# A change to a kernel

A Trainium2 kernel in raw Bass. Each change is traced through the code before it is run; then its result is given, and at the end why.

## The inputs

From the reference program:

~~~python
D_MODEL = 2048
BATCH = 1
SEQ = 256
DEPTH = 2
GRID_W = 64
CTX_LEN = 256
Q_BLOCK = 128
ROPE_THETA = 10000.0
EPS = 1e-6
ALPHA = (2 * DEPTH) ** 0.25
BETA = (8 * DEPTH) ** -0.25
N_EVEN = (DEPTH + 1) // 2
N_ODD = DEPTH // 2
CONV_WIDTH = D_MODEL // 2
CONV_SIZE = 3
MLA_HEADS = D_MODEL // 256
MLA_Q_RANK = 512
MLA_KV_RANK = 512
MLA_NOPE = 128
MLA_ROPE = 64
MLA_V = 128
MIX_EVEN = CONV_WIDTH + MLA_HEADS * MLA_V
EVEN_IN = 3 * CONV_WIDTH + MLA_Q_RANK + MLA_KV_RANK + MLA_ROPE + MIX_EVEN
GQA_HEAD_DIM = 128
GQA_HEADS = D_MODEL // GQA_HEAD_DIM
GQA_KV_HEADS = GQA_HEADS // 4
GQA_GROUP = GQA_HEADS // GQA_KV_HEADS
MIX_ODD = GQA_HEADS * GQA_HEAD_DIM
ODD_IN = MIX_ODD + 2 * GQA_KV_HEADS * GQA_HEAD_DIM + MIX_ODD
DEPTH_2 = 1
W_BRANCH = D_MODEL // 2
N_BRANCH = 3
NA_HEADS = 16
NA_HEAD_DIM = W_BRANCH // NA_HEADS
NA_WIN_H = 8
NA_WIN_W = 16
POOL_WINDOWS = (2, 4, 8, 16)
POOL_GROUPS = len(POOL_WINDOWS)
POOL_GROUP_DIM = W_BRANCH // POOL_GROUPS
RWKV_LORA = 64
def setup_inputs(seed=0):
    out = dict(first_inputs(seed))
    for name, value in second_inputs(seed + 1).items():
        if name != "x":
            out[name + "_2"] = value
    return out
def setup_inputs(seed=0):
    import zlib
    import numpy as np
    out = dict(_drawn_inputs(seed))
    spreads = {}
    factors = {'ctx': 8.0,
     'c_ctx': 4.717,
     'b_mod': 8.0,
     'a_q_norm': 8.0,
     'a_w_qb': 8.0,
     'a_kv_norm': 8.0,
     'a_w_kvb': 4.69,
     'c_w_in': 3.213,
     'c_q_norm': 8.0,
     'c_k_norm': 8.0,
     'c_w_out': 3.177,
     'norm_g_2': 3.87,
     'b_mod_2': 3.977,
     'na_rpb_2': 200.0,
     'pool_scale_2': 14.931,
     'rw_w2_2': 8.0,
     'rw_k_k_2': 128.843,
     'rw_k_a_2': 4.744,
     'rw_lnx_g_2': 64.0,
     'rw_lnx_b_2': 200.0}
    for name, (base, spread) in spreads.items():
        noise = np.random.default_rng([zlib.crc32(name.encode()), seed]).standard_normal(out[name].shape)
        drawn = base * np.exp(spread * noise) if base else spread * noise
        out[name] = jnp.asarray(drawn.astype(out[name].dtype))
    for name, factor in factors.items():
        out[name] = (out[name] * factor).astype(out[name].dtype)
    return out
~~~

## The kernel

This version passes the check below. Parts that the changes do not touch are left out, as marked.

~~~python
import math
from contextlib import ExitStack
import concourse.bass as bass
from concourse import mybir
F32 = mybir.dt.float32
ALU = mybir.AluOpType
ACT = mybir.ActivationFunctionType
AX = mybir.AxisListType.X
ds = bass.ds
P = 128
D = 2048
SEQ = 256
W = D // 2
# ... lines 14 to 20 left out
A_CONV, A_Q, A_KV, A_ROPE, A_GATE, A_END = 0, 3072, 3584, 4096, 4160, 6208
C_Q, C_K, C_V, C_GATE, C_END = 0, 2048, 2560, 3072, 5120
(H_NQ, H_NK, H_NV, H_NG, H_PU, H_PG, H_RR, H_RK, H_RV, H_RG, H_LORA, H_MERGE) = (
    [W * i for i in range(11)] + [10 * W + 128])
LAT, ALL4 = (0, 1), (0, 1, 2, 3)
# ... lines 26 to 34 left out
def seed(eng, *sems):
    for sem in sems:
        eng.sem_inc(sem, 1)
def wait(eng, sem, count):
    eng.wait_ge(sem, count + 1)
def gemm(nc, name, act_tile, KT, segments, kmap="kp", side=None):
# ... lines 41 to 43 left out
    with ExitStack() as st:
        wbuf = [st.enter_context(nc.sbuf_tensor(f"{name}_w{s}", [P, KT, NCH], F32)) for s in range(2)]
        stage = [st.enter_context(nc.sbuf_tensor(f"{name}_o{s}", [P, 4, NCH], F32)) for s in range(2)]
        ps = [st.enter_context(nc.psum_tensor(f"{name}_ps{s}", [P, 4, NCH], F32)) for s in range(2)]
# ... lines 48 to 50 left out
        stored = [nc.alloc_semaphore(f"{name}_stored{s}") for s in range(2)]
# ... lines 52 to 116 left out
def turn(nc, name, ident, tiles, width, out, norm=False, scale=None, shift=None):
    KT = width // P
# ... lines 119 to 121 left out
    with ExitStack() as st:
# ... lines 123 to 126 left out
        stat = st.enter_context(nc.sbuf_tensor(f"{name}_stat", [P, 4], F32))
        ps = [st.enter_context(nc.psum_tensor(f"{name}_ps{s}", [P, NCH], F32)) for s in range(4)]
        loaded = [nc.alloc_semaphore(f"{name}_loaded{s}") for s in range(2)]
        read_out = [nc.alloc_semaphore(f"{name}_read_out{s}") for s in range(2)]
        ready, turned, squared, rooted = [nc.alloc_semaphore(f"{name}_{s}")
# ... lines 132 to 134 left out
        for n, (tb, terms) in enumerate(tiles):
# ... lines 136 to 143 left out
        def evict(eng, n, tb, part):
            for b in range(part, NB, 2):
                eng.wait_ge(turned, NB * n + b + 1)
                for k in range(4 * b, min(KT, 4 * b + 4)):
# ... lines 148 to 151 left out
                    else:
                        last = eng.activation(out(k, tb), src, ACT.Identity,
                                              bias=shift(k, tb) if shift else 0.0,
                                              scale=scale(k, tb) if scale else 1.0)
# ... lines 156 to 163 left out
        def _(v):
            for n, tb, terms, s, loads, count in plan:
# ... lines 166 to 173 left out
                if norm:
# ... lines 175 to 178 left out
                    v.tensor_scalar(stat[:, 1:2], stat[:, 0:1], 1.0 / width, EPS,
                                    ALU.mult, ALU.add).then_inc(squared, 1)
                    v.wait_ge(rooted, n + 1)
# ... lines 182 to 185 left out
                v.sem_inc(ready, 1)
                evict(v, n, tb, 0)
        @block.scalar
        def _(act):
            for n, tb, terms, s, loads, count in plan:
                if norm:
                    act.wait_ge(squared, n + 1)
                    act.activation(stat[:, 2:3], stat[:, 1:2], ACT.Sqrt).then_inc(rooted, 1)
# ... lines 194 to 206 left out
def columns(nc, name, ident, jobs):
    with ExitStack() as st:
# ... lines 209 to 211 left out
        ps = [st.enter_context(nc.psum_tensor(f"{name}_ps{n}", [P, P], F32)) for n in range(len(jobs))]
        loaded, added, turned = [nc.alloc_semaphore(f"{name}_{s}")
# ... lines 214 to 225 left out
        def _(v):
# ... lines 227 to 231 left out
            v.sem_inc(added, 1)
# ... lines 233 to 236 left out
        def _(pe):
            pe.wait_ge(added, 1)
            for n in range(len(jobs)):
                pe.transpose(ps[n][:, :R[n]], a[n][:, :], ident[:R[n], :R[n]]).then_inc(turned, 1)
def add_and_norm(nc, name, tiles, gates, gain, bias, alpha, layer_norm):
    NG = len(gates)
    with ExitStack() as st:
        gate = st.enter_context(nc.sbuf_tensor(f"{name}_gate", [P, 2 * NG, D], F32))
        affine = st.enter_context(nc.sbuf_tensor(f"{name}_affine", [P, 2, D], F32))
        xb = [st.enter_context(nc.sbuf_tensor(f"{name}_x{s}", [P, D], F32)) for s in range(2)]
        yb = [st.enter_context(nc.sbuf_tensor(f"{name}_y{s}", [P, D], F32)) for s in range(2)]
        stat = st.enter_context(nc.sbuf_tensor(f"{name}_stat", [P, 8], F32))
        vec_loaded, squared, rooted, normed = [nc.alloc_semaphore(f"{name}_{s}")
                                               for s in ("vec_loaded", "squared", "rooted", "normed")]
        loaded = [nc.alloc_semaphore(f"{name}_loaded{s}") for s in range(2)]
        stored = [nc.alloc_semaphore(f"{name}_stored{s}") for s in range(2)]
        block = st.enter_context(nc.Block())
        rows = [r for pair in gates for r in pair]
# ... lines 255 to 265 left out
        def _(v):
# ... lines 267 to 270 left out
            for n, (x, y, dst, g) in enumerate(tiles):
                s = n % 2
                xt, yt = xb[s][:, :], yb[s][:, :]
# ... lines 274 to 285 left out
                v.tensor_scalar(stat[:, 3:4], stat[:, 2:3], 1.0 / D, EPS, ALU.mult, ALU.add).then_inc(squared, 1)
                v.wait_ge(rooted, n + 1)
# ... lines 288 to 295 left out
        def _(act):
            for n, (x, y, dst, g) in enumerate(tiles):
                act.wait_ge(squared, n + 1)
                act.activation(stat[:, 4:5], stat[:, 3:4], ACT.Sqrt).then_inc(rooted, 1)
# ... lines 300 to 303 left out
def rotate_heads(nc, name, items, cos_sin, gains=None):
# ... lines 305 to 307 left out
    with ExitStack() as st:
# ... lines 309 to 312 left out
        stat = st.enter_context(nc.sbuf_tensor(f"{name}_stat", [P, 4, hmax], F32))
        tables, squared, rooted, done = [nc.alloc_semaphore(f"{name}_{s}")
                                         for s in ("tables", "squared", "rooted", "done")]
        loaded = [nc.alloc_semaphore(f"{name}_loaded{s}") for s in range(2)]
        stored = [nc.alloc_semaphore(f"{name}_stored{s}") for s in range(2)]
# ... lines 318 to 327 left out
        def _(v):
            v.wait_ge(tables, 16 * n_tables)
            for n, (arr, H, _d, tb, gl) in enumerate(items):
# ... lines 331 to 333 left out
                if gains:
# ... lines 335 to 338 left out
                    v.tensor_scalar(stat[:, 1, :H], stat[:, 0, :H], 1.0 / d, EPS, ALU.mult, ALU.add).then_inc(squared, 1)
                    v.wait_ge(rooted, n + 1)
# ... lines 341 to 361 left out
                v.sem_inc(done, 1)
        @block.scalar
        def _(act):
            for n, (arr, H, _d, tb, gl) in enumerate(items):
                if gains:
                    act.wait_ge(squared, n + 1)
                    act.activation(stat[:, 2, :H], stat[:, 1, :H], ACT.Sqrt).then_inc(rooted, 1)
# ... lines 369 to 372 left out
def attention(nc, name, ident, loops, heads, q_tiles, parts, q_src, k_src, v_src, dv, out,
              scale, shared_k=False, bias=None, mask=None, key_tiles=None):
    UN = 4
# ... lines 376 to 386 left out
    with ExitStack() as st:
# ... lines 388 to 398 left out
        stat = sb("stat", [P, 4, UN])
        ps = [st.enter_context(nc.psum_tensor(f"{name}_ps{b}", [P, NCH], F32)) for b in range(8)]
        (qk_loaded, v_loaded, bias_loaded, mask_loaded, transposed, t_copied, scored, maxed, exped, p_turned,
         p_copied, summed, scaled, stored) = [nc.alloc_semaphore(f"{name}_{s}") for s in (
# ... lines 403 to 437 left out
        def _(pe):
            def body(o, i, it):
                wait(pe, qk_loaded, it * n_qk + n_qk)
                wait(pe, p_copied, it * UN)
                pe.sem_inc(fence, 1)
# ... lines 443 to 512 left out
        def _(act):
            def body(o, i, it):
                wait(act, p_turned, it * UN)
                wait(act, scaled, it * UN)
                for u in range(UN):
                    n = P * len(key_tiles[u % q_tiles])
                    wait(act, maxed, it * UN + (u + 1))
                    act.activation(prob[u][:, :n], ps[u][:, :n], ACT.Exp, bias=stat[:, 1, u:u + 1],
                                   scale=1.0 if bias else scale, accum_out=stat[:, 2, u:u + 1]).then_inc(exped, 1)
# ... lines 522 to 528 left out
        def _(pool):
            def body(o, i, it):
# ... lines 531 to 534 left out
                pool.sem_inc(out_free, 1)
            bodies(pool, body)
def short_conv(nc, name, proj, conv_w, out):
    def make(st):
# ... lines 539 to 542 left out
        taps_loaded, done = [nc.alloc_semaphore(f"{name}_{s}") for s in ("taps_loaded", "done")]
        loaded = [nc.alloc_semaphore(f"{name}_loaded{s}") for s in range(2)]
        stored = [nc.alloc_semaphore(f"{name}_stored{s}") for s in range(2)]
# ... lines 546 to 577 left out
def partial_mods(nc, name, cond, jobs):
    pairs = 3 * D // NCH // 2
    def make(st):
        wbuf = [st.enter_context(nc.sbuf_tensor(f"{name}_w{s}", [P, KD, NCH], F32)) for s in range(2)]
        acc = [st.enter_context(nc.sbuf_tensor(f"{name}_acc{s}", [P, 2, NCH], F32)) for s in range(2)]
        loaded, ready, acc_stored, acc_free = [[nc.alloc_semaphore(f"{name}_{n}{s}") for s in range(2)]
                                               for n in ("loaded", "ready", "acc_stored", "acc_free")]
        def gpsimd_program(pool):
# ... lines 586 to 589 left out
            for j, (w, cset, out) in enumerate(jobs):
                def body(i, more):
                    for s in range(2):
# ... lines 593 to 598 left out
                        pool.sem_inc(acc_free[s], 1)
# ... lines 600 to 604 left out
        def vector_program(v):
            for j, (w, cset, out) in enumerate(jobs):
                with v.Fori(0, pairs) as i:
                    for s in range(2):
# ... lines 609 to 618 left out
                        v.sem_inc(ready[s], 1)
        return vector_program, gpsimd_program
    return make
def sum_mods(nc, name, jobs):
    NC = 3 * D // NCH
    with ExitStack() as st:
# ... lines 625 to 627 left out
        ps = [st.enter_context(nc.psum_tensor(f"{name}_ps{b}", [1, NCH], F32)) for b in range(8)]
        made, summed, copied = [nc.alloc_semaphore(f"{name}_{s}") for s in ("made", "summed", "copied")]
        loaded, stored = [[nc.alloc_semaphore(f"{name}_{n}{s}") for s in range(2)] for n in ("loaded", "stored")]
# ... lines 631 to 664 left out
def pooling(nc, name, proj, mix, pool_w, pool_scale, out):
    G, GD = 4, W // 4
    with ExitStack() as st:
        u = st.enter_context(nc.sbuf_tensor(f"{name}_u", [P, 2, W], F32))
        mx = st.enter_context(nc.sbuf_tensor(f"{name}_mix", [P, G, 2, SEQ], F32))
        pw = st.enter_context(nc.sbuf_tensor(f"{name}_w", [P, G, 2, GD], F32))
        sc = st.enter_context(nc.sbuf_tensor(f"{name}_scale", [P, W], F32))
        diff = st.enter_context(nc.sbuf_tensor(f"{name}_diff", [P, G, 2, SEQ], F32))
        y = st.enter_context(nc.sbuf_tensor(f"{name}_y", [P, 2, W], F32))
        ps = [st.enter_context(nc.psum_tensor(f"{name}_ps{b}", [P, 2, GD], F32)) for b in range(G)]
        py = [st.enter_context(nc.psum_tensor(f"{name}_py{b}", [P, 2, GD], F32)) for b in range(G)]
        loaded, pooled, copied, mapped, scaled, stored = [
            nc.alloc_semaphore(f"{name}_{s}") for s in ("loaded", "pooled", "copied", "mapped", "scaled", "stored")]
        block = st.enter_context(nc.Block())
        @block.sync
        def _(sp):
            all_dma(sp, [(u[:, t, :], proj[padded_row(t):padded_row(t) + P, H_PU:H_PG]) for t in range(2)]
# ... lines 682 to 715 left out
NH, HD = 16, 64
F_A, F_B, F_K, F_BH, F_KH, F_WC, F_V, F_R = range(8)
def rwkv_features(nc, name, ident, proj, I, C, rw, spare):
    feat, bonus = rw["feat"], rw["bonus"]
    with ExitStack() as st:
        def sb(n, shape):
            return st.enter_context(nc.sbuf_tensor(f"{name}_{n}", shape, F32))
        vec = sb("vec", [P, 10, W])
        lora_w = sb("lora_w", [P, 2, W])
        sums = sb("sums", [P, 2, 4, P])
        z = [sb(f"z{j}", [P, 3, W]) for j in range(3)]
        lora, lora_t = sb("lora", [P, P]), sb("lora_t", [P, P])
        kk, gate_w, gate_a, kd_sum = sb("kk", [P, W]), sb("gate_w", [P, W]), sb("gate_a", [P, W]), sb("kd_sum", [P, W])
        ex = sb("ex", [P, 4, W])
        outs = [sb("o", [P, 7, W])[:, :, :], spare[:, :7 * W].rearrange("p (f c) -> p f c", f=7)]
        stat = sb("stat", [P, 4, NH])
        ps = [st.enter_context(nc.psum_tensor(f"{name}_ps{b}", [P, W], F32)) for b in range(4)]
        (vec_loaded, loaded, lora_turned, lora_ready, squared, rooted, pre_done, pre_biased, gates_ready,
         sums_done, exps_ready, feats_done, stored) = [nc.alloc_semaphore(f"{name}_{s}") for s in (
             "vec_loaded", "loaded", "lora_turned", "lora_ready", "squared", "rooted", "pre_done", "pre_biased",
             "gates_ready", "sums_done", "exps_ready", "feats_done", "stored")]
        block = st.enter_context(nc.Block())
        vecs = [I["rw_mu_2"][0, 0], I["rw_mu_2"][0, 1], I["rw_mu_2"][0, 2], I["rw_k_k_2"][0], I["rw_k_a_2"][0],
                I["rw_w0_2"][0, 0], I["rw_w0_2"][0, 1], I["rw_a0_2"][0, 0], I["rw_a0_2"][0, 1],
                I["rw_r_k_2"][0].rearrange("h d -> (h d)")]
# ... lines 741 to 748 left out
        def n_stored_before(step):
            return n_stored((step - 1) // 2, (step - 1) % 2) if step >= 1 else 0
        @block.sync
        def _(sp):
            for n in range(4):
                r = padded_row(n)
                sp.wait_ge(feats_done, 2 * n)
                sp.wait_ge(stored, n_stored(n, 0))
                zs = [(z[j][:, q, :], proj[r + off:r + off + P, c:c + W])
                      for j, c in ((0, H_RR), (1, H_RK), (2, H_RV)) if j > 0 or n < 2
                      for q, off in enumerate((0, -1, 1))]
                all_dma(sp, zs + [(lora[:, :], proj[r:r + P, H_LORA:H_MERGE])], loaded)
                if n == 0:
                    all_dma(sp, [(vec[:, j, :], a.partition_broadcast(P)) for j, a in enumerate(vecs)]
                            + [(lora_w[0:64, d, :], I["rw_w2_2"][0, d]) for d in range(2)]
                            + [(lora_w[64:128, d, :], I["rw_a2_2"][0, d]) for d in range(2)]
                            + [(sums[:, :, :, :], C["sums"].rearrange("d w s t -> s d w t"))], vec_loaded)
# ... lines 766 to 774 stand in the diff
                    v.tensor_tensor(z[j][:, 1, :], z[j][:, 1, :], z[j][:, 2, :], ALU.add)
                    v.drain()
                    v.scalar_tensor_tensor(z[j][:, 1, :], z[j][:, 1, :], 0.5, z[j][:, 0, :], ALU.mult, ALU.subtract)
                    v.drain()
                    v.tensor_tensor(z[j][:, 1, :], z[j][:, 1, :], vec[:, j, :], ALU.mult)
                    v.drain()
                    v.tensor_tensor(z[j][:, 0, :], z[j][:, 0, :], z[j][:, 1, :], ALU.add)
                    v.drain()
                r, k, vv = z[0][:, 0, :], z[1][:, 0, :], z[2][:, 0, :]
                v.tensor_tensor(kk[:, :], k, vec[:, 3, :], ALU.mult)
                v.drain()
                v.tensor_tensor(z[1][:, 1, :], kk[:, :], kk[:, :], ALU.mult)
                v.drain()
                v.tensor_reduce(stat[:, 0, :], z[1][:, 1, :].rearrange("p (h c) -> p h c", h=NH), AX,
                                ALU.add).then_inc(squared, 1)
                v.wait_ge(rooted, n + 1)
                v.tensor_scalar(stat[:, 2, :], stat[:, 1, :], 1e-12, None, ALU.max)
                v.drain()
                v.reciprocal(stat[:, 3, :], stat[:, 2, :])
                v.drain()
                kk3 = kk[:, :].rearrange("p (h c) -> p h c", h=NH)
# ... lines 796 to 806 stand in the diff
                    v.tensor_tensor(ka, kk[:, :], gate_a[:, :], ALU.mult)
                    v.drain()
                    v.tensor_tensor(kd, kd, k, ALU.mult)
                    v.drain()
                    v.tensor_tensor(kd, kd, k, ALU.add)
                    v.drain()
                    if lat and d == 0:
                        v.tensor_copy(kd_sum[:, :], kd)
                    elif lat:
                        v.tensor_tensor(kd_sum[:, :], kd_sum[:, :], kd, ALU.add)
                    v.wait_ge(exps_ready, step + 1)
                    v.wait_ge(stored, n_stored_before(step))
                    o = outs[step % 2]
# ... lines 820 to 825 stand in the diff
                        v.tensor_tensor(o[:, 6, :], r, ex[:, 1, :], ALU.mult)
                    if lat and d == 1:
                        t = z[0][:, 1, :]
                        v.drain()
                        v.tensor_tensor(t, kd_sum[:, :], r, ALU.mult)
                        v.drain()
                        v.tensor_tensor(t, t, vec[:, 9, :], ALU.mult)
                        v.drain()
                        v.tensor_reduce(stat[:, 0, :], t.rearrange("p (h c) -> p h c", h=NH), AX, ALU.add)
                        v.drain()
                        v.tensor_tensor(t.rearrange("p (h c) -> p h c", h=NH), vv.rearrange("p (h c) -> p h c", h=NH),
                                        stat[:, 0, :].unsqueeze(2).broadcast_to([P, NH, HD]), ALU.mult)
                    v.drain()
                    v.sem_inc(feats_done, 1)
        @block.tensor
        def _(pe):
            pe.wait_ge(vec_loaded, n_vec)
            for n in range(4):
                pe.wait_ge(loaded, n_loaded(n))
                pe.wait_ge(exps_ready, 2 * n)
                pe.transpose(ps[2][:, 0:P], lora[:, :], ident).then_inc(lora_turned, 1)
                pe.wait_ge(lora_ready, n + 1)
                for d in range(2):
                    step = 2 * n + d
                    pe.wait_ge(exps_ready, step)
# ... lines 851 to 854 left out
                    mm.then_inc(pre_done, 1)
                    pe.wait_ge(gates_ready, step + 1)
                    for q, bank in enumerate((2, 3, 0, 1)):
                        for c in range(2):
                            mm = pe.matmul(ps[bank][:, c * NCH:(c + 1) * NCH], sums[:, d, q, :],
                                           gate_w[:, c * NCH:(c + 1) * NCH], start=True, stop=True)
                    mm.then_inc(sums_done, 1)
        @block.scalar
        def _(act):
            for n in range(4):
                act.wait_ge(lora_turned, n + 1)
                act.activation(lora_t[0:64, :], ps[2][0:64, 0:P], ACT.Tanh)
# ... lines 867 to 874 stand in the diff
                    act.activation(gate_w[:, :], gate_w[:, :], ACT.Sigmoid)
# ... lines 876 to 881 stand in the diff
                    o = outs[step % 2]
                    act.activation(ex[:, 0, :], ps[2][:, :], ACT.Exp)
                    act.activation(ex[:, 1, :], ps[3][:, :], ACT.Exp)
                    act.activation(ex[:, 2, :], ps[3][:, :], ACT.Exp, scale=-1.0)
                    act.activation(ex[:, 3, :], ps[0][:, :], ACT.Exp)
                    act.activation(o[:, F_WC, :], ps[1][:, :], ACT.Exp)
                    act.drain()
                    act.sem_inc(exps_ready, 1)
        @block.gpsimd
        def _(pool):
            for n in range(4):
                rows = slice(n * P, (n + 1) * P)
                for d in range(2):
                    pool.wait_ge(feats_done, 2 * n + d + 1)
                    o = outs[d]
                    jobs = [(feat[d, f, rows, :], o[:, f, :]) for f in range(6)] + [(feat[d, F_V, rows, :], z[2][:, 0, :])]
                    if n < 2:
                        jobs.append((feat[d, F_R, rows, :], o[:, 6, :]))
                        if d == 1:
                            jobs.append((bonus[rows, :], z[0][:, 1, :]))
                    all_dma(pool, jobs, stored)
            pool.wait_ge(stored, n_stored(4, 0))
def rwkv_scan(nc, name, ident, C, rw):
    feat, scan = rw["feat"], rw["scan"]
    GW = HG * HD
    with ExitStack() as st:
# ... lines 908 to 920 left out
        ps = [[st.enter_context(nc.psum_tensor(f"{name}_ps{d}{b}", [P, HG, P], F32)) for b in range(4)] for d in range(2)]
        tables = nc.alloc_semaphore(f"{name}_tables")
        fences = [nc.alloc_semaphore(f"{name}_fence{n}") for n in range(2)]
        raw_loaded = [[nc.alloc_semaphore(f"{name}_raw_loaded{d}{s}") for s in range(2)] for d in range(2)]
        pe_done, dve_done, act_done, pool_done, y_stored, y_free = [
            [nc.alloc_semaphore(f"{name}_{s}{d}") for d in range(2)]
# ... lines 927 to 947 left out
        def _(sp):
# ... lines 949 to 953 left out
            with sp.Fori(0, NH // HG) as g:
                for s, (tf, tr, lat) in enumerate(steps):
                    for d in range(2):
                        if s < 2:
                            wait(sp, pe_done[d], g * total["pe"])
                            sp.sem_inc(fences[1], 1)
                            wait(sp, pool_done[d], g * total["pool"])
                        else:
                            after(sp, d, "pe", g, s - 2, "chain2")
                            sp.sem_inc(fences[1], 1)
                            after(sp, d, "pool", g, s - 2, "dg")
                        sp.sem_inc(fences[1], 1)
# ... lines 966 to 973 left out
        def _(pe):
# ... lines 975 to 977 left out
            def turned(d, g, s, lat):
# ... lines 979 to 985 left out
                for j, f in enumerate((F_A, F_B, F_K, F_R)[:4 if lat else 3]):
                    for p in range(2):
                        mm = pe.transpose(ps[d][j // 2][:, 2 * (j % 2) + p, :], raw[s % 2][d][:, f, p * P:(p + 1) * P], ident)
# ... lines 989 to 1038 left out
            def outer(d, g, s, lat):
                after(pe, d, "act", g, s, "tz")
                pe.sem_inc(fences[0], 1)
# ... lines 1042 to 1057 left out
            def chain(i):
                def f(d, g, s, lat):
                    after(pe, d, "dve", g, s, "pm" if i == 0 else "m1")
                    pe.sem_inc(fences[0], 1)
# ... lines 1062 to 1091 left out
        def _(v):
# ... lines 1093 to 1096 left out
            def at_(d, g, s, lat):
# ... lines 1098 to 1104 left out
                v.sem_inc(dve_done[d], 1)
            def ak(d, g, s, lat):
# ... lines 1107 to 1111 left out
                v.sem_inc(dve_done[d], 1)
            def rbt_(d, g, s, lat):
# ... lines 1114 to 1117 left out
                v.sem_inc(dve_done[d], 1)
            def level(k):
                def f(d, g, s, lat):
# ... lines 1121 to 1125 left out
                    v.sem_inc(dve_done[d], 1)
                return f
            def pm_(d, g, s, lat):
                after(v, d, "pe", g, s, "outer")
                after(v, d, "pool", g, s, "dg")
                v.tensor_tensor(pm[d][:, :, :], ps[d][1][:, :, :HD], dg[d][:, :, :], ALU.add).then_inc(dve_done[d], 1)
            def m_(i):
                def f(d, g, s, lat):
# ... lines 1134 to 1138 left out
                    v.tensor_tensor(m[d][b, :, :], ps[d][0][b, :, i * HD:(i + 1) * HD], m0[d][b, :, :],
                                    ALU.add).then_inc(dve_done[d], 1)
# ... lines 1141 to 1154 left out
        def _(act):
            def copies(name_of_product, pairs):
                def f(d, g, s, lat):
# ... lines 1158 to 1161 left out
                    act.sem_inc(act_done[d], 1)
# ... lines 1163 to 1182 left out
        def _(pool):
            wait(pool, tables, 32)
            eye = ident.unsqueeze(1).broadcast_to([P, HG, P])
            with pool.Fori(0, NH // HG) as g:
                for s, (tf, tr, lat) in enumerate(steps):
                    for d in range(2):
                        after(pool, d, "dve", g, s, "at")
                        pool.tensor_tensor(tm[d][:, :, :], tm[d][:, :, :], eye, ALU.add)
                        pool.tensor_tensor(tmt[d][:, :, :], tmt[d][:, :, :], eye, ALU.add).then_inc(pool_done[d], 1)
# ... lines 1192 to 1200 left out
                    if lat:
# ... lines 1202 to 1206 left out
                        for d in range(2):
                            pool.wait_ge(y_stored[d], g * 32 + 16 * (s - 1))
                            pool.sem_inc(y_free[d], 1)
def rwkv_readout(nc, name, rw, I, out):
    with ExitStack() as st:
        def sb(n, shape):
            return [st.enter_context(nc.sbuf_tensor(f"{name}_{n}{s}", shape, F32)) for s in range(2)]
        y, y2, bo, stat = sb("y", [P, W]), sb("y2", [P, W]), sb("bonus", [P, W]), sb("stat", [P, 5, NH])
        affine = st.enter_context(nc.sbuf_tensor(f"{name}_affine", [P, 2, W], F32))
        loaded, squared, rooted, done, stored = [nc.alloc_semaphore(f"{name}_{s}") for s in (
# ... lines 1217 to 1230 left out
        def _(v):
            v.wait_ge(loaded, 16 * 8)
            for t in range(2):
# ... lines 1234 to 1237 left out
                v.tensor_reduce(s[:, 0, :], y3, AX, ALU.add)
# ... lines 1239 to 1245 left out
                v.tensor_reduce(s[:, 0, :], z3, AX, ALU.add)
                v.drain()
                v.tensor_scalar(s[:, 2, :], s[:, 0, :], 1.0 / HD, LNX_EPS, ALU.mult, ALU.add).then_inc(squared, 1)
                v.wait_ge(rooted, t + 1)
# ... lines 1250 to 1255 left out
                v.tensor_tensor(yt, yt, affine[:, 1, :], ALU.add)
                v.drain()
                v.tensor_tensor(yt, yt, bo[t][:, :], ALU.add).then_inc(done, 1)
        @block.scalar
        def _(act):
            for t in range(2):
                act.wait_ge(squared, t + 1)
                act.activation(stat[t][:, 3, :], stat[t][:, 2, :], ACT.Sqrt).then_inc(rooted, 1)
# ... lines 1264 to 1267 left out
def build(nc, I, C, result, kind="Internal", upto=99):
    def dram(name, shape):
        return nc.dram_tensor(name, shape, F32, kind=kind).ap()
    mods = dram("s_mods", (3, 2, 3 * D))
    parts = dram("s_parts", (2, 2, P, 3 * D))
    proj_a = dram("s_proj_a", (2 * (SEQ + 2), A_END))
    q_a = dram("s_q_a", (2 * SEQ, 8 * 192))
    kv_a = dram("s_kv_a", (2 * SEQ, 8 * 256))
# ... lines 1276 to 1282 left out
    proj_h = dram("s_proj_h", (2 * (SEQ + 2), H_MERGE))
    merge = dram("s_merge", (SEQ, 3 * D))
    mix_h = dram("s_mix_h", (3, SEQ, W))
    branch = dram("s_branch", (3, SEQ, D))
    y_h = dram("s_y_h", (SEQ, D))
    rw = {"feat": dram("s_feat", (2, 8, 2 * SEQ, W)), "scan": dram("s_scan", (2, SEQ, W)),
          "bonus": dram("s_bonus", (SEQ, W))}
    def rows(a, tb):
        return a[tb * P:(tb + 1) * P, :]
    def prow(a, tb):
        return a[padded_row(tb):padded_row(tb) + P, :]
    mark = nc.snapshot_sems()
    with ExitStack() as st:
        ident_t = st.enter_context(nc.sbuf_tensor("ident", [P, P], F32))
        turned = st.enter_context(nc.sbuf_tensor("turned", [P, KD * 4 * P], F32))
        cond = st.enter_context(nc.sbuf_tensor("cond", [P, 2, KD, 2], F32))
        cols = [st.enter_context(nc.sbuf_tensor(f"cols{l}", [P, 96], F32)) for l in range(3)]
        norm_cols = st.enter_context(nc.sbuf_tensor("norm_cols", [P, 24], F32))
        ident = ident_t[:, :]
        def xt(T, base=0):
            def view(k, tb):
                a = base + k * T + (tb % (T // P)) * P
                return turned[:, a:a + P]
            return view
        with ExitStack() as s2:
            raw = s2.enter_context(nc.sbuf_tensor("cond_raw", [P, 2, 2, KD], F32))
            zero = s2.enter_context(nc.sbuf_tensor("zero", [4, 4096], F32))
            loaded, zeroed, stored = [nc.alloc_semaphore(n) for n in ("cond_loaded", "zeroed", "zeros_stored")]
            block = s2.enter_context(nc.Block())
            @block.sync
            def _(sp):
                vecs = [I["c"][0, :], I["c_ctx"], I["c_2"][0, :], I["c_ctx_2"]]
                all_dma(sp, [(raw[:, j // 2, j % 2, :], c.rearrange("(p k) -> p k", p=P)) for j, c in enumerate(vecs)]
                        + [(ident, C["ident"])], loaded)
                sp.wait_ge(zeroed, 1)
                gap = SEQ + 1
                n = all_dma(sp, [(proj_a[r:r + 1, 0:3072], zero[0:1, 0:3072]) for r in (0, gap, gap + 1, 2 * gap + 1)]
                            + [(proj_h[r:r + 1, H_RR:H_RG], zero[0:1, 0:3072]) for r in (0, gap, gap + 1, 2 * gap + 1)],
# ... lines 1321 to 1329 left out
        gemm(nc, "mods", lambda k, tb: cond[:, tb, k, :], KD,
             [(w, (l // 2,), None, lambda tb, l=l: mods[l])
              for l, w in enumerate((I["w_mod"][0],))], kmap="pk")
        def vrows(v):
            return v.rearrange("(r p) -> r p", p=P)
        biases = (I["b_mod"][0], I["b_mod"][1], I["b_mod_2"][0])
        columns(nc, "cols", ident,
                [([vrows(mods[l, 0]), vrows(mods[l, 1])], [vrows(biases[l])] * 2, cols[l][:, :]) for l in range(1)]
                + [([vrows(I["a_q_norm"][0]), vrows(I["a_kv_norm"][0]), vrows(I["norm_g_2"][0])], None,
                    norm_cols[:, :])])
        def one_plus_scale(layers):
            with ExitStack() as s2:
                block = s2.enter_context(nc.Block())
                @block.vector
                def _(v):
                    for l in layers:
                        for c in range(2):
                            sc = cols[l][:, c * 48 + KD:c * 48 + 2 * KD]
                            v.tensor_scalar(sc, sc, 1.0, None, ALU.add)
                            if l == 2:
                                v.drain()
                                v.tensor_tensor(sc, sc, norm_cols[:, 8:24], ALU.mult)
# ... lines 1352 to 1357 left out
        ctx_x, lat_x = I["ctx"][0], I["x"][0]
        def src0(tb):
            return rows(lat_x, tb) if tb < 2 else rows(ctx_x, tb - 2)
        turn(nc, "in_a", ident, [(tb, [(src0(tb), None)]) for tb in ALL4], D, xt(512), scale=col(0, 1), shift=col(0, 0))
        w = I["a_w_in"][0]
        gemm(nc, "gemm_a", xt(512), KD,
             [(w[:, a:b], ALL4, f, lambda tb, a=a, b=b: prow(proj_a, tb)[:, a:b])
              for a, b, f in ((A_Q, A_ROPE, None), (A_CONV, A_Q, None), (A_ROPE, A_GATE, None),
                              (A_GATE, A_END, ACT.Silu))],
             side=partial_mods(nc, "pmods", cond, [(I["w_mod"][1], 0, parts[0]), (I["w_mod_2"][0], 1, parts[1])]))
        sum_mods(nc, "smods", [(parts[l - 1, c], mods[l, c:c + 1, :]) for l in (1, 2) for c in range(2)])
        mark = clear_semaphores(nc, mark)
        columns(nc, "cols_later", ident,
                [([vrows(mods[l, 0]), vrows(mods[l, 1])], [vrows(biases[l])] * 2, cols[l][:, :]) for l in (1, 2)])
        one_plus_scale((1, 2))
# ... lines 1373 to 1386 stand in the diff
        rotate_heads(nc, "rope_a",
                     [(q_heads[tb * P:(tb + 1) * P, :, 128:192], 8, 64, tb, None) for tb in LAT]
                     + [(prow(proj_a, tb)[:, A_ROPE:A_GATE].unsqueeze(1), 1, 64, tb, None) for tb in LAT],
                     (C["rope64"][0], C["rope64"][1]))
        def tiled(a):
            return a.rearrange("(t p) c -> p t c", p=P)
        def k_src_a(o, i, h, p):
            if p == 0:
                return [(0, tiled(kv_a[:, ds(i * 256, 128)]))]
            return [(2 * s, tiled(proj_a[s * (SEQ + 2) + 1:s * (SEQ + 2) + 1 + SEQ, A_ROPE:A_GATE])) for s in range(2)]
        attention(nc, "att_a", ident, (1, 8), 1, 4, (128, 64),
                  lambda o, i, h, p: [(0, tiled(q_a[:, ds(i * 192 + 128 * p, (128, 64)[p])]))],
                  k_src_a, lambda o, i, h: [(0, tiled(kv_a[:, ds(i * 256 + 128, 128)]))], 128,
                  lambda o, i, h, t: mix_a[t * P:(t + 1) * P, ds(i * 128 + W, 128)],
                  192 ** -0.5, key_tiles=[ALL4, ALL4, (2, 3), (2, 3)])
        if upto < 2:
            return
        turn(nc, "mix_a", ident, [(tb, [(rows(mix_a, tb), prow(proj_a, tb)[:, A_GATE:A_END])]) for tb in ALL4], D, xt(512))
        gemm(nc, "gemm_ao", xt(512), KD, [(I["a_w_out"][0], ALL4, None, lambda tb: rows(y_a, tb))])
        add_and_norm(nc, "norm_a", [(src0(tb), rows(y_a, tb), rows(x_a, tb), tb // 2) for tb in ALL4],
                     [(mods[0, c, 2 * D:], I["b_mod"][0, 2 * D:]) for c in range(2)],
                     I["ln_g"][0], I["ln_b"][0], ALPHA, True)
# ... lines 1409 to 1411 left out
        turn(nc, "in_c", ident, [(tb, [(rows(x_a, tb), None)]) for tb in ALL4], D, xt(512), scale=col(1, 1), shift=col(1, 0))
        w = I["c_w_in"][0]
        gemm(nc, "gemm_c", xt(512), KD,
             [(w[:, a:b], tbs, f, lambda tb, a=a, b=b: rows(proj_c, tb)[:, a:b])
              for a, b, tbs, f in ((C_K, C_GATE, ALL4, None), (C_Q, C_K, LAT, None), (C_GATE, C_END, LAT, ACT.Silu))])
        rotate_heads(nc, "rope_c",
                     [(rows(proj_c, tb)[:, C_Q:C_V].rearrange("t (h c) -> t h c", h=20), 20, 128, tb,
                       [(0, 16, 0), (16, 20, 1)]) for tb in LAT]
                     + [(rows(proj_c, tb)[:, C_K:C_V].rearrange("t (h c) -> t h c", h=4), 4, 128, None,
                         [(0, 4, 1)]) for tb in (2, 3)],
                     (C["rope128"][0], C["rope128"][1]), [I["c_q_norm"][0], I["c_k_norm"][0]])
        attention(nc, "att_c", ident, (4, 2), 2, 2, (128,),
# ... lines 1424 to 1428 left out
        turn(nc, "mix_c", ident, [(tb, [(rows(mix_c, tb), rows(proj_c, tb)[:, C_GATE:C_END])]) for tb in LAT], D, xt(256))
        gemm(nc, "gemm_co", xt(256), KD, [(I["c_w_out"][0], LAT, None, lambda tb: rows(y_c, tb))])
        add_and_norm(nc, "norm_c", [(rows(x_a, tb), rows(y_c, tb), rows(x_c, tb), 0) for tb in LAT],
                     [(mods[1, 0, 2 * D:], I["b_mod"][1, 2 * D:])], I["ln_g"][1], I["ln_b"][1], ALPHA, True)
# ... lines 1433 to 1435 left out
        def src2(tb):
            return rows(x_c, tb) if tb < 2 else rows(I["ctx_2"][0], tb - 2)
        turn(nc, "in_h", ident, [(tb, [(src2(tb), None)]) for tb in ALL4], D, xt(512), norm=True,
             scale=col(2, 1), shift=col(2, 0))
        w = I["w_in_2"][0]
        gemm(nc, "gemm_h", xt(512), KD,
             [(w[:, a:b], tbs, f, lambda tb, a=a, b=b: prow(proj_h, tb)[:, a:b]) for a, b, tbs, f in (
                 (H_NQ, H_NK, LAT, None), (H_NK, H_NG, ALL4, None), (H_NG, H_PU, LAT, ACT.Silu),
                 (H_PU, H_PG, LAT, None), (H_PG, H_RR, LAT, ACT.Silu), (H_RR, H_RK, LAT, None),
                 (H_RK, H_RG, ALL4, None), (H_RG, H_LORA, LAT, ACT.Silu), (H_LORA, H_MERGE, ALL4, None))]
             + [(w[:, H_MERGE:], LAT, ACT.Sigmoid, lambda tb: rows(merge, tb))])
        if upto < 5:
            return
        def seg_tiled(c0, n):
            return [(2 * s, tiled(proj_h[s * (SEQ + 2) + 1:s * (SEQ + 2) + 1 + SEQ, ds(c0, n)])) for s in range(2)]
        attention(nc, "att_h", ident, (1, 8), 2, 2, (64,),
# ... lines 1452 to 1454 left out
                  lambda o, i, h, t: mix_h[0, t * P:(t + 1) * P, ds(i * 128 + h * 64, 64)],
                  64 ** -0.5, bias=lambda o, i, h: C["na_bias"][ds(i * 2 + h, 1)].rearrange("a (t p) k -> p (a t) k", p=P),
                  mask=C["na_mask"])
        mark = clear_semaphores(nc, mark)
        pooling(nc, "pool", proj_h, C["pool_mix"], I["pool_w_2"][0], I["pool_scale_2"][0], mix_h[1])
        if upto < 6:
            return
        rwkv_features(nc, "feat", ident, proj_h, I, C, rw, turned)
        if upto < 7:
            return
        rwkv_scan(nc, "scan", ident, C, rw)
        rwkv_readout(nc, "readout", rw, I, mix_h[2])
# ... lines 1467 to 1478 stand in the diff
        add_and_norm(nc, "norm_h", [(rows(x_c, tb), rows(y_h, tb), rows(result[0], tb), 0) for tb in LAT],
                     [(mods[2, 0, 2 * D:], I["b_mod_2"][0, 2 * D:])], I["final_g_2"], None, 1.0, False)
_INS = ["x", "c", "ctx", "c_ctx", "w_mod", "b_mod", "ln_g", "ln_b", "a_w_in", "a_conv_w", "a_q_norm", "a_w_qb",
        "a_kv_norm", "a_w_kvb", "a_w_out", "c_w_in", "c_q_norm", "c_k_norm", "c_w_out", "c_2", "ctx_2", "c_ctx_2",
        "norm_g_2", "w_mod_2", "b_mod_2", "w_in_2", "pool_w_2", "pool_scale_2", "rw_mu_2", "rw_w0_2",
        "rw_w2_2", "rw_a0_2", "rw_a2_2", "rw_k_k_2", "rw_k_a_2", "rw_r_k_2", "rw_lnx_g_2", "rw_lnx_b_2",
        "w_branch_2", "w_out_2", "final_g_2"]
def constants(np):
    f = np.float32
    C = {"ident": np.eye(P, dtype=f)}
    t = np.arange(SEQ)
    pos = (np.floor(t / 64).astype(f), (t % 64).astype(f))
# ... lines 1491 to 1512 left out
    before, upto = i[:, None] < i[None, :], i[:, None] <= i[None, :]
# ... lines 1514 to 1526 left out
def kernel(**inputs):
# ... lines 1528 to 1531 left out
    arrays, I, C = {}, {}, {}
    for name in _INS:
        arrays[f"in_{name}"] = np.ascontiguousarray(inputs[name])
        I[name] = nc.dram_tensor(f"in_{name}", arrays[f"in_{name}"].shape, F32, kind="ExternalInput").ap()
# ... lines 1536 to 1542 left out
    for name, a in made.items():
        arrays[f"const_{name}"] = a
        C[name] = nc.dram_tensor(f"const_{name}", a.shape, F32, kind="ExternalInput").ap()
    result = nc.dram_tensor("out_0", (1, SEQ, D), F32, kind="ExternalOutput").ap()
    build(nc, I, C, result)
    r = _run(nc, [arrays], core_ids=[0])
    return r.results[0]["out_0"]
~~~

## The check

Each version is built for the chip and then run in the instruction-level simulator with its race detector on. The run must end, and the outputs must be finite and agree with the reference within bounds. A version can fail by a data race, a semaphore race, a deadlock, NaN or inf, wrong values, a read of memory that it has not written, or a refusal by the build. The simulator fills memory that was never written with NaN and refuses most reads of bytes that still belong to an earlier tile.

## Change 1, to the kernel above

~~~diff
--- before.py
+++ after.py
@@ -766,9 +766,17 @@
         @block.vector
         def _(v):
             v.wait_ge(vec_loaded, n_vec)
+            def add_biases(step):
+                d = step % 2
+                v.wait_ge(pre_done, step + 1)
+                v.tensor_tensor(gate_w[:, :], ps[0][:, :], vec[:, 5 + d, :], ALU.add)
+                v.tensor_tensor(gate_a[:, :], ps[1][:, :], vec[:, 7 + d, :], ALU.add)
+                v.drain()
+                v.sem_inc(pre_biased, 1)
             for n in range(4):
                 v.wait_ge(loaded, n_loaded(n))
                 lat = n < 2
+                add_biases(2 * n)
                 for j in range(3):
                     if j == 0 and not lat:
                         continue
@@ -796,11 +804,6 @@
                 v.tensor_tensor(kk3, kk3, stat[:, 3, :].unsqueeze(2).broadcast_to([P, NH, HD]), ALU.mult)
                 for d in range(2):
                     step = 2 * n + d
-                    v.wait_ge(pre_done, step + 1)
-                    v.tensor_tensor(gate_w[:, :], ps[0][:, :], vec[:, 5 + d, :], ALU.add)
-                    v.tensor_tensor(gate_a[:, :], ps[1][:, :], vec[:, 7 + d, :], ALU.add)
-                    v.drain()
-                    v.sem_inc(pre_biased, 1)
                     v.wait_ge(gates_ready, step + 1)
                     ka, kd = z[1][:, 1, :], z[1][:, 2, :]
                     v.scalar_tensor_tensor(kd, gate_a[:, :], 1.0, vec[:, 4, :], ALU.subtract, ALU.mult)
@@ -820,6 +823,8 @@
                     v.scalar_tensor_tensor(o[:, F_A, :], kk[:, :], -1.0, ex[:, 0, :], ALU.mult, ALU.mult)
                     v.tensor_tensor(o[:, F_B, :], ka, ex[:, 2, :], ALU.mult)
                     v.tensor_tensor(o[:, F_K, :], kd, ex[:, 2, :], ALU.mult)
+                    if d == 0:
+                        add_biases(step + 1)
                     v.tensor_tensor(o[:, F_BH, :], ka, ex[:, 3, :], ALU.mult)
                     v.tensor_tensor(o[:, F_KH, :], kd, ex[:, 3, :], ALU.mult)
                     if lat:
@@ -867,8 +872,6 @@
                 act.activation(lora_t[64:128, :], ps[2][64:128, 0:P], ACT.Copy)
                 act.drain()
                 act.sem_inc(lora_ready, 1)
-                act.wait_ge(squared, n + 1)
-                act.activation(stat[:, 1, :], stat[:, 0, :], ACT.Sqrt).then_inc(rooted, 1)
                 for d in range(2):
                     step = 2 * n + d
                     act.wait_ge(pre_biased, step + 1)
@@ -876,6 +879,9 @@
                     act.activation(gate_a[:, :], gate_a[:, :], ACT.Sigmoid)
                     act.drain()
                     act.sem_inc(gates_ready, 1)
+                    if d == 0:
+                        act.wait_ge(squared, n + 1)
+                        act.activation(stat[:, 1, :], stat[:, 0, :], ACT.Sqrt).then_inc(rooted, 1)
                     act.wait_ge(sums_done, step + 1)
                     act.wait_ge(feats_done, step)
                     act.wait_ge(stored, n_stored_before(step))
@@ -1373,14 +1379,14 @@
         if upto < 1:
             return
         mark = clear_semaphores(nc, mark)
-        q_lat = xt(512)
-        kv_lat = xt(512, 4 * 512)
-        turn(nc, "q_lat", ident, [(tb, [(prow(proj_a, tb)[:, A_Q:A_KV], None)]) for tb in ALL4], 512, q_lat,
-             norm=True, scale=lambda k, tb: norm_cols[:, k:k + 1])
-        turn(nc, "kv_lat", ident, [(tb, [(prow(proj_a, tb)[:, A_KV:A_ROPE], None)]) for tb in ALL4], 512, kv_lat,
-             norm=True, scale=lambda k, tb: norm_cols[:, 4 + k:5 + k])
-        gemm(nc, "gemm_q", q_lat, 4, [(I["a_w_qb"][0], ALL4, None, lambda tb: rows(q_a, tb))])
-        gemm(nc, "gemm_kv", kv_lat, 4, [(I["a_w_kvb"][0], ALL4, None, lambda tb: rows(kv_a, tb))],
+        def latents(k, tb):
+            return xt(512, (tb // 4) * 4 * 512)(k, tb % 4)
+        turn(nc, "lat", ident,
+             [(4 * j + tb, [(prow(proj_a, tb)[:, a:a + 512], None)]) for j, a in enumerate((A_Q, A_KV)) for tb in ALL4],
+             512, latents, norm=True, scale=lambda k, tb: norm_cols[:, tb // 4 * 4 + k:tb // 4 * 4 + k + 1])
+        gemm(nc, "gemm_lat", latents, 4,
+             [(I["a_w_qb"][0], ALL4, None, lambda tb: rows(q_a, tb)),
+              (I["a_w_kvb"][0], (4, 5, 6, 7), None, lambda tb: rows(kv_a, tb - 4))],
              side=short_conv(nc, "conv", proj_a, I["a_conv_w"][0], lambda tb: rows(mix_a, tb)[:, 0:W]))
         q_heads = q_a.rearrange("t (h c) -> t h c", h=8)
         kv_heads = kv_a.rearrange("t (h c) -> t h c", h=8)
@@ -1467,12 +1473,14 @@
         if upto < 8:
             return
         mark = clear_semaphores(nc, mark)
-        for b, gate0 in enumerate((H_NG, H_PG, H_RG)):
-            turn(nc, f"mix_h{b}", ident, [(tb, [(rows(mix_h[b], tb), prow(proj_h, tb)[:, gate0:gate0 + W])]) for tb in LAT],
-                 W, xt(256, b * 8 * 256))
-        for b in range(3):
-            gemm(nc, f"gemm_b{b}", xt(256, b * 8 * 256), 8,
-                 [(I["w_branch_2"][0, b], LAT, None, lambda tb, b=b: rows(branch[b], tb))])
+        def branches(k, tb):
+            return xt(256, (tb // 2) * 8 * 256)(k, tb % 2)
+        turn(nc, "mix_h", ident,
+             [(2 * b + t, [(rows(mix_h[b], t), prow(proj_h, t)[:, gate0:gate0 + W])])
+              for b, gate0 in enumerate((H_NG, H_PG, H_RG)) for t in LAT], W, branches)
+        gemm(nc, "gemm_b", branches, 8,
+             [(I["w_branch_2"][0, b], (2 * b, 2 * b + 1), None, lambda tb: rows(branch[tb // 2], tb % 2))
+              for b in range(3)])
         turn(nc, "merged", ident, [(tb, [(rows(branch[b], tb), rows(merge, tb)[:, b * D:(b + 1) * D]) for b in range(3)])
                                    for tb in LAT], D, xt(256))
         gemm(nc, "gemm_ho", xt(256), KD, [(I["w_out_2"][0], LAT, None, lambda tb: rows(y_h, tb))])
~~~

### Trace

1. The hunks in order.
 - Vector program, top: new helper `add_biases(step)` waits `pre_done`, reads `ps[0]`, `ps[1]` and `vec` rows 5+d and 7+d, writes `gate_w`, `gate_a`, drains, increments `pre_biased`. It is called with `2 * n` before the `z` mixing.
 - Vector program, start of the `d` loop: the same five lines go, their `v.drain()` included.
 - Vector program, after `F_K`: with d == 0, `add_biases(step + 1)`.
 - Scalar program: the `squared` wait and the Sqrt into `stat[:, 1, :]` move from before the `d` loop to after `gates_ready`, d == 0 only.
 - Latents: two turns and two gemms become one each, tile indices 0..7, over `turned`.
 - Branches: three turns and three gemms become one each, indices 0..5.

2. Can the new order of waits deadlock? Trip n=0: the PE transposes `lora`, and ACT fills `lora_t` and increments `lora_ready`. The PE then runs the pre matmuls and `pre_done` becomes 1. Vector in `add_biases(0)` passes at 1 and sets `pre_biased` to 1. ACT does both sigmoids, sets `gates_ready` to 1, and waits `squared` >= 1. Vector needs nothing from ACT to reach the `tensor_reduce` that increments `squared`. ACT gives `rooted` 1, and Vector continues. ACT waits `sums_done` >= 1, which the PE gives after `gates_ready` 1. Step 1: the PE waits `exps_ready` >= 1, then raises `pre_done` to 2; Vector, already past `exps_ready` 1, takes it. ACT at step 1 waits `pre_biased` >= 2, supplied in mid-step 0, and `feats_done` >= 1, supplied at the end of step 0. No cycle closes. At n=3 the values are 7 and 8 in the same pattern, and each increment has one source.

3. Does the early write of `gate_w` meet the PE still reading it? For `add_biases(1)`, `pre_done` 2 comes after the PE waited `exps_ready` >= 1, which ACT gives only after `act.wait_ge(sums_done, step + 1)`. The sums matmuls of step 0 have completed by then. For `add_biases(2)` at n=1, `pre_done` 3 comes after `pe.wait_ge(exps_ready, 2 * n)` with value 2, behind `sums_done` 2. Ordered on both.

4. Does it overwrite `gate_a` before its reader? In step 0 the readers are the `kd` operation and `v.tensor_tensor(ka, kk[:, :], gate_a[:, :], ALU.mult)`, both before a `v.drain()` that precedes `F_A`. ACT's later in-place sigmoid waits `pre_biased`, incremented after the helper's drain. `F_BH` and `F_KH` read `ka`, `kd` and `ex`, not the gates. `ex` is rewritten only after `feats_done` >= step + 1.

5. PSUM banks: each `ps[b]` is 1024 fp32, 4 KiB, two banks, eight in all. While Vector reads `ps[0]` and `ps[1]` the PE is held at `pe.wait_ge(gates_ready, step + 1)`, which needs the `pre_biased` that follows the reads. ACT's Exp reads of the same banks ended before `exps_ready`, on which `pre_done` depends. One PSUM input per Vector add is legal. No two engines share a bank here.

6. The moved Sqrt reads `stat[:, 0, :]` after `squared` and increments `rooted` on completion. The bonus reduction that reuses `stat[:, 0, :]` runs at d == 1, past `v.wait_ge(rooted, n + 1)`. That buffer is safe.

7. Now the removed block. What stood between the last write of `kk` and its next read? The write is `v.tensor_tensor(kk3, kk3, stat[:, 3, :]...)`, and `kk3` is a view of `kk`. Before the change came `pre_done`, two adds and `v.drain()`. The hunk counts fix the new text at d == 0: line 804, old line 796, is the `kk3` write, then the `for`, `step`, `v.wait_ge(gates_ready, step + 1)`, the `ka, kd` naming and `v.scalar_tensor_tensor(kd, gate_a...)` as old line 806. The next printed line, old 807, is `v.tensor_tensor(ka, kk[:, :], gate_a[:, :], ALU.mult)`. No line is left out between them, and no drain stands there.

8. Does `gates_ready` order it? ACT increments it after `pre_biased`, which for step 2n Vector now gives at the top of trip n, before `kk` is even computed. At n=0 its value 1 can be present long before the `kk3` write issues. The wait is about ACT's work and says nothing of `kk3`. The `rooted` wait comes before the write as well. The `kk3` operation has no `then_inc`.

9. Does Vector's own queue order it? The Trainium skill's VectorE page states that the pipeline flush after each operation does not make a same-engine read-after-write safe. It wants a semaphore, though it measured that one intervening Vector operation removed the stale read. Here one operation, the `kd` one, does intervene, so the chip may read the right values. That is a timing observation, not a completion wait. The kernel drains its other printed dependent pairs, and it drains `kd` after one intervening operation too, before `v.tensor_tensor(kd, kd, k, ALU.mult)`. A detector that asks for an ordering between write and read finds none for `kk`, [128, 1024] fp32, on every trip n=0..3.

10. At d == 1 the `kk` read lies behind many drains, so only d == 0 is exposed. `F_A` reads `kk` after the drain following `ka`, also clear.

11. Latents: `latents` puts indices 0..3 at base 0 and 4..7 at base 2048, each 4 × 512 columns, ending at 4096 of 8192. Scale columns are `tb // 4 * 4 + k`: 0..3, then 4..7, matching the old `k` and `4 + k`. Outputs `rows(kv_a, tb - 4)` give 0..3. The body of `gemm` is left out, so its use of a segment's indices is unread. Both sources and weights have 512 contraction rows.

12. Branches: index 2b+t maps to base b*2048 and column block t, ending at 6144. `branch[tb // 2]` and `tb % 2` return b and t. `gate0` and `b` are used inside the comprehension, not in a late lambda, so no late binding enters.

13. Weighing: the waits form no cycle, PSUM and gate buffers are ordered, and both merges map indices correctly. The one fault is the lost drain between the `kk3` write and the `ka` read of `kk`, an unordered pair on every schedule. The forecast is a data race on `kk` in the first trip; a wrong value on the chip is less likely, since the intervening operation tends to hide it.

Verdict before the run: it fails with a data race (chance of passing: 12 in 100).

### Result

The version failed with a data race.

~~~text
RaceCondition: Single-core race (core 0)
READ(feat_kk) without proper synchronization with prior op WRITE(feat_kk) which is DVE instruction #1729, but this READ is only synchronized with DVE instructions through #1728.
Prior Instruction I-8201 : DVE TensorTensor out=[dt.float32@feat_kk_set:[[1024, 128], [1, 1024]]] in=[dt.float32@feat_kk_set:[[1024, 128], [1, 1024]], dt.float32@feat_stat_set+48:[[64, 128], [1, 16], [0, 64]]] op=AluOpType.mult 
Current Instruction I-8204 : DVE TensorTensor out=[dt.float32@feat_z1_set+1024:[[3072, 128], [1, 1024]]] in=[dt.float32@feat_kk_set:[[1024, 128], [1, 1024]], dt.float32@feat_gate_a_set:[[1024, 128], [1, 1024]]] op=AluOpType.mult 
~~~

## Trying a fix

Step 7 found this fault. DVE #1729 is the `kk3` multiply (I-8201), which writes `feat_kk`; I-8204 is the `ka` multiply, ordered only through #1728. A drain straight after the write restores what the removed block supplied. No other printed pair lost its drain.

~~~diff
--- before.py
+++ after.py
@@ -803,4 +803,5 @@
                 kk3 = kk[:, :].rearrange("p (h c) -> p h c", h=NH)
                 v.tensor_tensor(kk3, kk3, stat[:, 3, :].unsqueeze(2).broadcast_to([P, NH, HD]), ALU.mult)
+                v.drain()
                 for d in range(2):
                     step = 2 * n + d
~~~

The drain completes the `kk3` write before the `d` loop, so both the `ka` read and the later `F_A` read of `kk` are ordered in all four trips. It touches no semaphore, so no count or wait order changes. The merged `gemm_lat` stands earlier in the program than the reported race, but its values were not yet compared, and the merged branch turn and gemm come later with left-out bodies. Those are the remaining risk; a pass is likely. Chance of passing: 90 in 100.

The patched version passed the check.

The run confirms that the drain after the `kk3` multiply removes the reported race and that no other fault shows behind it; the patched version was not run on a chip. The patch cures the fault and keeps the early bias adds, the moved Sqrt and both merges. It directly holds back only Vector work that follows the multiply; other engines are affected only where they wait for that work. No run tested any hunk of the change alone.

## Why change 1 failed

The rule that decides: on Vector, a same-engine read after a write needs an explicit ordering. The Trainium skill's VectorE page says that the automatic flush does not supply it. Before the change, the `v.drain()` of the bias block protected the `kk` pair.

Chip: unclear, not run. The same page measured that one intervening Vector operation removed the stale read in its cases, and one intervenes here. That is no stated guarantee for this pair.

The trace in hindsight. The forecast was right, by the real cause. Step 7 decided it, step 8 showed that `gates_ready` cannot replace the lost drain, and step 9 separated the checker's demand from the chip's likely behaviour. The result settles the doubt of step 9 for the check: the intervening operation does not count as ordering. Step 11 left the body of `gemm` unread, and the bank argument of step 5 rests partly on left-out matmul lines; the patched version keeps both merges and the moved Sqrt, and passes.

To carry over. When a block of Vector instructions is moved within its program, check which unrelated write and read its `drain` also separated, and whether a drain, or a wait for an increment that is itself ordered after that write has completed, still stands between the two. A wait that merely stands later in the program, such as the one on `gates_ready` here, is not enough.
